# A change to a kernel

A Trainium2 kernel in Tile. Each change is traced through the code before it is run; then its result is given, and at the end why.

## The inputs

From the reference program:

~~~python
D_MODEL = 1024
BATCH = 1
SEQ = 1024
DEPTH = 1
DEC_BATCH = 1
DEC_SEQ = 32
PAST_LEN = 512
CHUNK = 64
RET_HEADS = 4
RET_DK = 128
RET_DV = 128
SB_HEADS = 8
SB_DH = 64
SB_BLOCK = 128
MIX_WIDTH = RET_HEADS * RET_DV + SB_HEADS * SB_DH
N_MEM = 256
MEM_HEADS = 4
MEM_DH = D_MODEL // MEM_HEADS
D_FF = 2816
CONV_W = 3
ROPE_BASE = 10000.0
LN_EPS = 1e-5
RMS_EPS = 1e-6
DN_ALPHA = (2.0 * DEPTH) ** 0.25
DN_BETA = (8.0 * DEPTH) ** -0.25
IN_SIZES = (RET_HEADS * RET_DK, RET_HEADS * RET_DK, RET_HEADS * RET_DV, RET_HEADS * RET_DV,
            SB_HEADS * SB_DH, SB_HEADS * SB_DH, SB_HEADS * SB_DH)
IN_WIDTH = sum(IN_SIZES)
IN_SPLITS = tuple(int(s) for s in np.cumsum(IN_SIZES)[:-1])
kernel_name = "retention_stickbreaking_hybrid_stream_step"
_first_inputs = setup_inputs
_narrow_inputs = setup_inputs
~~~

The reference program's inputs, by name, type and shape:

~~~text
x_prompt: float32 [1, 1024, 1024]
x_sample: float32 [1, 32, 1024]
cache_sb_k: float32 [1, 1, 8, 512, 64]
cache_sb_v: float32 [1, 1, 8, 512, 64]
state_ret: float32 [1, 1, 4, 128, 128]
state_ffn_conv: float32 [1, 1, 2, 5632]
cache_mem_k: float32 [1, 1, 4, 256, 256]
cache_mem_v: float32 [1, 1, 4, 256, 256]
mem_prompt: float32 [1, 256, 1024]
w_in: float32 [1, 1024, 3584]
w_o: float32 [1, 1024, 1024]
ln1_g: float32 [1, 1024]
ln1_b: float32 [1, 1024]
w_q_mem: float32 [1, 1024, 1024]
w_k_mem: float32 [1, 1024, 1024]
w_v_mem: float32 [1, 1024, 1024]
w_o_mem: float32 [1, 1024, 1024]
ln2_g: float32 [1, 1024]
ln2_b: float32 [1, 1024]
w_up: float32 [1, 1024, 5632]
conv_w: float32 [1, 3, 5632]
conv_b: float32 [1, 5632]
w_down: float32 [1, 2816, 1024]
ln3_g: float32 [1, 1024]
ln3_b: float32 [1, 1024]
~~~

## The kernel

This version passes the check below.

~~~python
import math
from contextlib import ExitStack
import numpy as np
import concourse.bass as bass
import concourse.tile as tile
from concourse import mybir
from concourse._compat import with_exitstack
F32 = mybir.dt.float32
F32R = mybir.dt.float32r
AF = mybir.ActivationFunctionType
ALU = mybir.AluOpType
PSUM = bass.MemoryType.PSUM
D = 1024
KT = 8
NP = 1024
NS = 32
NT = NP + NS
NCH = 3
CWS = (384, 384, 288)
CO = (0, 384, 768)
RH = 4
SBH = 8
SDH = 64
PAST = 512
NMEM = 256
MH = 4
MDH = 256
DFF = 2816
NF = DFF // 128
LN_EPS = 1e-5
RMS_EPS = 1e-6
ALPHA = 2.0 ** 0.25
C_COS, C_SIN, C_QD, C_KD, C_MASK, C_INV, C_VAL, C_ID = 0, 576, 1152, 1156, 1160, 1288, 1320, 1352
C_W = 1480
GAMMA = [1.0 - 2.0 ** (-5.0 - h) for h in range(RH)]
def constants():
    pos = np.zeros((128, 9))
    p = np.arange(128)
    for t in range(8):
        pos[:, t] = 128 * t + p
    pos[:, 8] = PAST + p
    inv = (10000.0 ** (-np.arange(64) / 64.0)).astype(np.float32)
    ang = (pos.astype(np.float32)[:, :, None] * inv[None, None, :]).astype(np.float64)
    c = np.zeros((128, C_W), np.float64)
    c[:, C_COS:C_COS + 576] = np.cos(ang).reshape(128, 576)
    c[:, C_SIN:C_SIN + 576] = np.sin(ang).reshape(128, 576)
    for h in range(RH):
        c[:, C_QD + h] = GAMMA[h] ** (p + 1.0)
        c[:, C_KD + h] = GAMMA[h] ** (-(p + 1.0)) * 128.0 ** -0.5
    c[:, C_MASK:C_MASK + 128] = p[None, :] >= p[:, None]
    c[:, C_ID:C_ID + 128] = np.eye(128)
    q = p % 32
    s = np.arange(32)
    c[:, C_INV:C_INV + 32] = s[None, :] >= q[:, None]
    c[:, C_VAL:C_VAL + 32] = s[None, :] < q[:, None]
    return c.astype(np.float32)
@with_exitstack
def trunk(ctx: ExitStack, tc: tile.TileContext, I, O):
    nc = tc.nc
    ET = ctx.enter_context
    dma = nc.sync.dma_start
    dma_out = nc.sync.dma_start
    def pool(name, space=None, side=None):
        kw = {"space": space} if space is not None else {}
        if side:
            kw["side"] = side
        return tc.tile_pool(name=name, bufs=1, reuse_waits="tile", **kw)
    dr = ET(tc.tile_pool(name="dr", bufs=1, space=bass.MemoryType.DRAM))
    qT_s = dr.tile([512, NT], F32, name="qT_s")
    mix_s = dr.tile([8, 128, KT, 128], F32, name="mix_s")
    mixs_s = dr.tile([128, KT, NS], F32, name="mixs_s")
    o_s = dr.tile([8, 128, KT, 128], F32, name="o_s")
    os_s = dr.tile([128, KT, NS], F32, name="os_s")
    x1_s = dr.tile([NT, D], F32, name="x1_s")
    x2_s = dr.tile([NT, D], F32, name="x2_s")
    cpool = ET(tc.tile_pool(name="cpool", bufs=1))
    wp = ET(tc.tile_pool(name="wp", bufs=9))
    rawp = ET(tc.tile_pool(name="rawp", bufs=4))
    xa = ET(tc.tile_pool(name="xa", bufs=1))
    ident = cpool.tile([128, 128], F32, name="ident")
    mhalf = cpool.tile([128, 1], F32, name="mhalf")
    nc.gpsimd.memset(mhalf, -0.5)
    def raw_tile(shape, name):
        return rawp.tile(shape, F32, name=name, tag="raw")
    def split(raw, hi, lo):
        nc.scalar.copy(hi, raw)
        nc.vector.tensor_tensor(out=lo, in0=raw, in1=hi.bitcast(F32), op=ALU.subtract)
    def load_w(src, shape, name):
        raw = raw_tile(shape, "r" + name)
        dma(out=raw, in_=src)
        hi = wp.tile(shape, F32R, name=name + "h", tag="w")
        lo = wp.tile(shape, F32R, name=name + "l", tag="w")
        split(raw, hi, lo)
        return hi, lo
    def rsqrt(out, var, eps):
        nc.gpsimd.tensor_scalar(out=out, in0=var, scalar1=eps, scalar2=None, op0=ALU.add)
        nc.gpsimd.tensor_tensor(out=out, in0=out, in1=mhalf[:out.shape[0]], op=ALU.pow)
    def mm(out, lhsT, rhs, start, stop):
        nc.tensor.matmul(out, lhsT, rhs, start=start, stop=stop)
    def activations(name):
        return [xa.tile([128, KT, 2, w], F32R, name=f"{name}{c}", tag=f"xc{c}") for c, w in enumerate(CWS)]
    def weave(main, side):
        tm, ts = sum(c for c, _ in main), sum(c for c, _ in side)
        side, dm, ds = list(side), 0.0, 0.0
        for c, f in main:
            f()
            dm += c
            while side and ds + 0.5 * side[0][0] <= dm / tm * ts:
                ds += side[0][0]
                side.pop(0)[1]()
        for _, f in side:
            f()
    PARTS = ((0, 3), (3, 6), (6, 8))
    def feat_chunk(acc, wh, wl, X, ks=(0, KT)):
        for k in range(*ks):
            xh, xl = X(k)
            mm(acc, wh[:, k], xh, k == 0, False)
            mm(acc, wh[:, k], xl, False, False)
            mm(acc, wl[:, k], xh, False, k == KT - 1)
    def chunk_of(XC, c):
        return lambda k: (XC[c][:, k, 0], XC[c][:, k, 1])
    def fold_sample(out, acc):
        nc.scalar.copy(out, acc[32:64, :out.shape[1]])
        nc.vector.tensor_tensor(out=out, in0=acc[0:32, :out.shape[1]], in1=out, op=ALU.add)
    ps = ET(tc.tile_pool(name="ps", bufs=2, space=PSUM))
    turns = [0]
    def bank(tag, name, shape=(128, 512)):
        return ps.tile(list(shape), F32, name=name, tag=tag)
    def acc_tile():
        turns[0] += 1
        return bank("pa" if turns[0] % 2 else "pb", "acc")
    RP = ExitStack()
    rp_ = RP.enter_context(pool("rp", side="right"))
    SBP = ExitStack()
    sb = SBP.enter_context(pool("sb"))
    def acc1():
        return bank("pa", "acc1")
    def tr_tile():
        return bank("pc", "tr")
    XC = activations("x")
    def load_x(c, js=range(4)):
        for j in js:
            raw = sb.tile([128, 2, CWS[c]], F32, name=f"rx{c}_{j}", tag="fb"[j % 2], bufs=2)
            dma(out=raw, in_=I[f"xT{c}"][:, 2 * j:2 * j + 2])
            split(raw, XC[c][:, 2 * j:2 * j + 2, 0], XC[c][:, 2 * j:2 * j + 2, 1])
    def qk_chunk(m, w, c):
        st = {}
        def part(p):
            if p == 0:
                st["acc"] = acc1()
            acc = st["acc"]
            feat_chunk(acc[:, :CWS[c]], w[m][0], w[m][1], chunk_of(XC, c), PARTS[p])
            if p == 2:
                ev = rp_.tile([128, 512], F32, name="ev", tag="ev", bufs=2)
                nc.scalar.copy(ev[:, :CWS[c]], acc[:, :CWS[c]])
                dst = qT_s if m < 4 else O["kT"]
                dma_out(out=dst[128 * (m % 4):128 * (m % 4) + 128, CO[c]:CO[c] + CWS[c]], in_=ev[:, :CWS[c]])
        return [(len(range(*PARTS[p])) * 3 * CWS[c] * 0.00042, lambda p=p: part(p)) for p in range(3)]
    first = {}
    raw = raw_tile([128, KT, 128], "rwqk0")
    first[0] = tuple(wp.tile([128, KT, 128], F32R, name="wqk0" + x, tag="w") for x in "hl")
    for j in range(4):
        ks = slice(2 * j, 2 * j + 2)
        dma(out=raw[:, ks], in_=I["wqk"][0, :, ks])
        split(raw[:, ks], first[0][0][:, ks], first[0][1][:, ks])
        load_x(0, (j,))
    first[4] = load_w(I["wqk"][4], [128, KT, 128], "wqk4")
    first[1] = load_w(I["wqk"][1], [128, KT, 128], "wqk1")
    load_x(1)
    first[5] = load_w(I["wqk"][5], [128, KT, 128], "wqk5")
    load_x(2)
    for c in range(NCH):
        for m in (0, 4, 1, 5):
            for _, f in qk_chunk(m, first, c):
                f()
    cst = rp_.tile([128, C_ID], F32, name="cst")
    dma(out=cst, in_=I["consts"][:, 0:C_ID])
    dma(out=ident, in_=I["consts"][:, C_ID:C_ID + 128])
    xs = rp_.tile([128, KT, 64], F32R, name="xs")
    nc.gpsimd.tensor_copy(out=xs.rearrange("p k (a b) -> p k a b", a=2), in_=XC[2][:, :, :, 256:288].bitcast(F32))
    def token_tile(acc, W, t, ks=(0, KT)):
        for k in range(*ks):
            wh, wl = (x[:, k % 2] for x in W[k // 2])
            if t < 8:
                xc, sl = XC[t // 3], slice(128 * (t % 3), 128 * (t % 3) + 128)
                mm(acc, xc[:, k, 0, sl], wh, k == 0, False)
                mm(acc, xc[:, k, 0, sl], wl, False, False)
                mm(acc, xc[:, k, 1, sl], wh, False, k == KT - 1)
            else:
                mm(acc[:64], xs[:, k], wh, k == 0, False)
                mm(acc[:64], xs[:, k], wl, False, k == KT - 1)
    Wv = [load_w(I["wv"][u], [128, 2, 512], f"wv{u}") for u in range(4)]
    for t in range(9):
        acc = acc1()
        token_tile(acc, Wv, t)
        n = 128 if t < 8 else NS
        ev = rp_.tile([128, 512], F32, name="ev", tag="ev", bufs=2)
        if t < 8:
            nc.scalar.copy(ev, acc)
        else:
            fold_sample(ev[:NS], acc)
        dma_out(out=O["v"][128 * t:128 * t + n], in_=ev[:n])
    def retention_weights(h):
        return [load_w(I["wret"][h, u], [128, 2, 512], f"wr{h}_{u}") for u in range(4)]
    RW, RS = {}, {}
    def retention_tile(h, t):
        n = 128 if t < 8 else NS
        st = {}
        def load():
            if t == 8:
                RW[h] = retention_weights(h)
                RS[h, 8] = rp_.tile([128, 128], F32, name="S0", tag="S0", bufs=1)
                dma(out=RS[h, 8], in_=I["state_ret"][h])
        def part(p):
            if p == 0:
                st["acc"] = acc1()
            token_tile(st["acc"], RW[h], t, PARTS[p])
        def post():
            if t < 8:
                src = st["acc"]
            else:
                src = rp_.tile([128, 512], F32, name="ev", tag="ev", bufs=2)
                fold_sample(src[:NS], st["acc"])
            cosb = cst[:n, C_COS + 64 * t:C_COS + 64 * t + 64].unsqueeze(1).broadcast_to([n, 2, 64])
            sinb = cst[:n, C_SIN + 64 * t:C_SIN + 64 * t + 64].unsqueeze(1).broadcast_to([n, 2, 64])
            ra = rp_.tile([128, 2, 2, 64], F32, name="ra", tag="ra", bufs=2)
            rb = rp_.tile([128, 2, 2, 64], F32, name="rb", tag="rb", bufs=1)
            for i, cc in ((0, C_QD), (1, C_KD)):
                v_in = src[:n, 128 * i:128 * i + 128].rearrange("p (a b) -> p a b", a=2)
                sc = cst[:n, cc + h:cc + h + 1]
                nc.vector.scalar_tensor_tensor(out=ra[:n, i], in0=v_in, scalar=sc, in1=cosb,
                                               op0=ALU.mult, op1=ALU.mult)
                nc.vector.scalar_tensor_tensor(out=rb[:n, i], in0=v_in, scalar=sc, in1=sinb,
                                               op0=ALU.mult, op1=ALU.mult)
            sg = rp_.tile([128, 128], F32, name="sg", tag="sg", bufs=2)
            nc.scalar.activation(sg[:n], src[:n, 384:512], AF.Sigmoid)
            vr = rp_.tile([128, 128], F32, name="vr", tag="vr", bufs=2)
            nc.scalar.copy(vr[:n], src[:n, 256:384])
            nc.vector.scalar_tensor_tensor(out=sg[:n], in0=src[:n, 384:512], scalar=math.sqrt(128.0), in1=sg[:n],
                                           op0=ALU.mult, op1=ALU.mult)
            nc.gpsimd.tensor_tensor(out=ra[:n, :, 0], in0=ra[:n, :, 0], in1=rb[:n, :, 1], op=ALU.subtract)
            nc.gpsimd.tensor_tensor(out=ra[:n, :, 1], in0=ra[:n, :, 1], in1=rb[:n, :, 0], op=ALU.add)
            st.update(vr=vr, sg=sg, q=ra[:n, 0].rearrange("p a b -> p (a b)"), k=ra[:n, 1].rearrange("p a b -> p (a b)"))
        def turn():
            tr = tr_tile()
            nc.tensor.transpose(tr[:, 0:n], st["q"], ident[:n, :n])
            nc.tensor.transpose(tr[:, 128:128 + n], st["k"], ident[:n, :n])
            qk = rp_.tile([128, 2, 128], F32, name="qk", tag="qk", bufs=2)
            nc.scalar.copy(qk[:, :, :n], tr[:, 0:256].rearrange("p (a b) -> p a b", a=2)[:, :, :n])
            st.update(qT=qk[:, 0, :n], kT=qk[:, 1, :n])
        def scores():
            rp = bank("pd", "rps")
            mm(rp[:n, 0:n], st["kT"], st["qT"], True, True)
            sm = rp_.tile([128, 128], F32, name="sm", tag="sm", bufs=1)
            nc.vector.tensor_tensor(out=sm[:n, :n], in0=rp[:n, 0:n], in1=cst[:n, C_MASK:C_MASK + n], op=ALU.mult)
            st.update(rp=rp, sm=sm)
        def mix():
            S = RS.get((h, t))
            rp, sm, vr, sg = st["rp"], st["sm"], st["vr"], st["sg"]
            mm(rp[:n, 128:256], sm[:n, :n], vr[:n], True, S is None)
            if S is not None:
                mm(rp[:n, 128:256], st["qT"], S, False, True)
            mm(rp[:, 256:384], st["k"], vr[:n], True, True)
            sq = rp_.tile([128, 128], F32, name="sq", tag="sq", bufs=1)
            ss = rp_.tile([128, 1], F32, name="ss", tag="ss", bufs=2)
            nc.scalar.activation(sq[:n], rp[:n, 128:256], AF.Square, accum_out=ss[:n])
            nc.vector.tensor_tensor(out=sg[:n], in0=rp[:n, 128:256], in1=sg[:n], op=ALU.mult)
            cdec = GAMMA[h] ** n
            S_new = rp_.tile([128, 128], F32, name="S", tag="S", bufs=2)
            if S is None:
                nc.vector.tensor_scalar(out=S_new, in0=rp[:, 256:384], scalar1=cdec, scalar2=None, op0=ALU.mult)
            else:
                nc.gpsimd.tensor_scalar(out=S, in0=S, scalar1=cdec, scalar2=None, op0=ALU.mult)
                nc.vector.scalar_tensor_tensor(out=S_new, in0=rp[:, 256:384], scalar=cdec, in1=S,
                                               op0=ALU.mult, op1=ALU.add)
            RS[h, t + 1] = S_new
            if t >= 7:
                dma_out(out=O["st_p" if t == 7 else "st_s"][h], in_=S_new)
            rsqrt(ss[:n], ss[:n], 128.0 * RMS_EPS)
            nc.scalar.activation(sg[:n], sg[:n], AF.Copy, scale=ss[:n])
        def store():
            tr2 = tr_tile()
            nc.tensor.transpose(tr2[:, 0:n], st["sg"][:n], ident[:n, :n])
            ro = rp_.tile([128, 128], F32, name="ro", tag="ro", bufs=2)
            nc.scalar.copy(ro[:, :n], tr2[:, 0:n])
            dma_out(out=mix_s[t, :, h] if t < 8 else mixs_s[:, h], in_=ro[:, :n])
        return dict(load=load, part=part, post=post, turn=turn, scores=scores, mix=mix, store=store, n=n)
    def retention_steps(tiles):
        T = [retention_tile(h, t) for h, t in tiles]
        N = len(T)
        out = []
        get = lambda i: T[i] if 0 <= i < N else None
        for i in range(N + 2):
            cur, one, two = get(i), get(i - 1), get(i - 2)
            def step(p, cur=cur, one=one, two=two):
                if p == 0:
                    if cur:
                        cur["load"]()
                        cur["part"](0)
                    if two:
                        two["mix"]()
                elif p == 1:
                    if cur:
                        cur["part"](1)
                    if one:
                        one["turn"]()
                    if two:
                        two["store"]()
                else:
                    if cur:
                        cur["part"](2)
                        cur["post"]()
                    if one:
                        one["scores"]()
            for p in range(3):
                out.append((2.0 if cur else 0.4, lambda p=p, step=step: step(p)))
        return out
    def z_tile():
        return bank("pb", "z")
    def pv_tile():
        return bank("pd", "pv")
    def fold_o(pv, e, w):
        ot = sb.tile([128, 256], F32, name="ot", tag="ot", bufs=2)
        sl = slice(64 * e, 64 * e + 64)
        nc.scalar.copy(ot[sl, :w], pv[64:128, :w])
        nc.vector.tensor_tensor(out=ot[sl, :w], in0=pv[0:64, :w], in1=ot[sl, :w], op=ALU.add)
        return ot[sl, :w]
    def dup_load(raw, src):
        dma(out=raw[0:64], in_=src)
        dma(out=raw[64:128], in_=src)
    def stick_head(hd):
        m, e = hd // 2, hd % 2
        rows = slice(64 * hd, 64 * hd + 64)
        H, F, AT = {}, {}, {}
        def prepare():
            qr = raw_tile([128, NP], f"qr{hd}")
            dup_load(qr, qT_s[rows, 0:NP])
            kr = raw_tile([128, NP], f"kr{hd}")
            dup_load(kr, O["kT"][rows, 0:NP])
            vr = raw_tile([128, 8, 64], f"vr{hd}")
            dma(out=vr, in_=O["v"][0:NP, rows].rearrange("(t p) d -> p t d", p=128))
            q = sb.tile([128, NP], F32R, name="sq_", tag="sbq", bufs=2)
            nc.scalar.copy(q, qr)
            nc.vector.tensor_tensor(out=q[64:128], in0=qr[64:128], in1=q[64:128].bitcast(F32), op=ALU.subtract)
            kh = sb.tile([128, 1088], F32R, name="kh", tag="kst", bufs=3)
            kl = sb.tile([128, 1088], F32R, name="kl", tag="kst", bufs=3)
            split(kr, kh[:, :NP], kl[:, :NP])
            v = sb.tile([128, 10, 128], F32R, name="v", tag="sbv", bufs=2)
            split(vr, v[:, 0:8, 0:64], v[:, 0:8, 64:128])
            H.update(q=q, kh=kh, kl=kl, v=v)
        def score(i):
            q, kh, kl = H["q"], H["kh"], H["kl"]
            w = 128 * (i + 1)
            npc = (w + 511) // 512
            pw = max(w // npc, 256)
            f = sb.tile([128, NP], F32, name="f", tag="f", bufs=2)
            b = sb.tile([128, NP], F32, name="b", tag="b", bufs=2)
            for pc in range(npc - 1, -1, -1):
                z = z_tile()
                c0 = pc * pw
                c1 = min(c0 + pw, w)
                mm(z[:, :pw], q[:, 128 * i:128 * i + 128], kh[:, c0:c0 + pw], True, False)
                mm(z[:, :pw], q[:, 128 * i:128 * i + 128], kl[:, c0:c0 + pw], False, True)
                nc.scalar.activation(f[:, c0:c1], z[:, :c1 - c0], AF.Sigmoid, scale=-0.125)
                nc.scalar.activation(b[:, c0:c1], z[:, :c1 - c0], AF.Sigmoid, scale=0.125)
            dg = slice(128 * i, w)
            nc.gpsimd.affine_select(out=f[:, dg], in_=f[:, dg], pattern=[[-1, 128]], compare_op=ALU.is_gt,
                                    fill=1.0, base=0, channel_multiplier=1)
            nc.gpsimd.affine_select(out=b[:, dg], in_=b[:, dg], pattern=[[-1, 128]], compare_op=ALU.is_gt,
                                    fill=0.0, base=0, channel_multiplier=1)
            nc.vector.tensor_tensor_scan(out=f[:, :w][:, ::-1], data0=f[:, :w][:, ::-1], data1=f[:, :w][:, ::-1],
                                         initial=1.0, op0=ALU.mult, op1=ALU.bypass)
            nc.vector.tensor_tensor(out=b[:, :w - 1], in0=b[:, :w - 1], in1=f[:, 1:w], op=ALU.mult)
            F[i] = b
        def turn(i, g):
            half = i % 2
            if half == 0 and g == 0:
                for gg in range((i + 5) // 4):
                    AT[gg] = tuple(sb.tile([128, 4, 256], F32R, name=x, tag="at", bufs=4) for x in ("ath", "atl"))
                jz = i + 1
                for x in AT[jz // 4]:
                    nc.gpsimd.memset(x[:, jz % 4, 0:128].bitcast(F32), 0.0)
            j0, j1 = 4 * g, min(4 * g + 4, i + 1)
            tr = tr_tile()
            for j in range(j0, j1):
                nc.tensor.transpose(tr[:, 128 * (j - j0):128 * (j - j0) + 128], F[i][:, 128 * j:128 * j + 128], ident)
            src = tr[:, :128 * (j1 - j0)].rearrange("p (a b) -> p a b", b=128)
            ah, al = AT[g]
            dsl = slice(128 * half, 128 * half + 128)
            split(src, ah[:, 0:j1 - j0, dsl], al[:, 0:j1 - j0, dsl])
        def value(i):
            pv = pv_tile()
            for j in range(i + 1):
                ah, al = AT[j // 4]
                mm(pv[:, :256], H["v"][:, j], ah[:, j % 4], j == 0, False)
                mm(pv[:, :256], H["v"][:, j], al[:, j % 4], False, j == i)
            o = fold_o(pv, e, 256)
            dma_out(out=mix_s[i - 1:i + 1, 64 * e:64 * e + 64, 4 + m].rearrange("t p c -> p t c"),
                    in_=o.rearrange("p (t c) -> p t c", t=2))
        blocks = []
        for i in range(8):
            tv = [(0.7 * min(4, i + 1 - 4 * g), lambda i=i, g=g: turn(i, g)) for g in range((i + 4) // 4)]
            if i % 2:
                tv.append((0.25 * (i + 1), lambda i=i: value(i)))
            blocks.append(((0.6 * (i + 1), lambda i=i: score(i)), tv))
        return (2.0, prepare), blocks
    NK = PAST + NS
    def stick_sample(m):
        H = {}
        def prepare():
            kr = raw_tile([128, 2, NK], f"ckr{m}")
            for half in range(2):
                hs = slice(64 * half, 64 * half + 64)
                dma(out=kr[hs, :, 0:PAST], in_=I["ck"][m])
                dma(out=kr[hs, :, PAST:NK], in_=O["kT"][128 * m:128 * m + 128, NP:NT].rearrange("(e d) t -> d e t", e=2))
            qr = sb.tile([128, 2, NS], F32, name="qrs", tag="qrs", bufs=1)
            for half in range(2):
                dma(out=qr[64 * half:64 * half + 64], in_=qT_s[128 * m:128 * m + 128, NP:NT].rearrange("(e d) t -> d e t", e=2))
            vr = raw_tile([128, 5, 2, 64], f"cvr{m}")
            dma(out=vr[:, 0:4].rearrange("p t e d -> p t (e d)"), in_=I["cv"][m])
            dma(out=vr[:NS, 4].rearrange("p e d -> p (e d)"), in_=O["v"][NP:NT, 128 * m:128 * m + 128])
            kh = sb.tile([128, 2, NK], F32R, name="kh", tag="kst", bufs=3)
            kl = sb.tile([128, 2, NK], F32R, name="kl", tag="kst", bufs=3)
            split(kr, kh, kl)
            v = sb.tile([128, 5, 2, 128], F32R, name="v", tag="sbv", bufs=2)
            split(vr[:, 0:4], v[:, 0:4, :, 0:64], v[:, 0:4, :, 64:128])
            split(vr[:NS, 4], v[:NS, 4, :, 0:64], v[:NS, 4, :, 64:128])
            q = sb.tile([128, 2, 64], F32R, name="qs", tag="qs", bufs=1)
            nc.gpsimd.memset(q.bitcast(F32), 0.0)
            for e in range(2):
                qe = q[:, e, 32 * e:32 * e + 32]
                nc.scalar.copy(qe, qr[:, e])
                nc.vector.tensor_tensor(out=qe[64:128], in0=qr[64:128, e], in1=qe[64:128].bitcast(F32), op=ALU.subtract)
            H.update(kh=kh, kl=kl, v=v, q=q)
        def score():
            q, kh, kl = H["q"], H["kh"], H["kl"]
            f = sb.tile([128, NP], F32, name="f", tag="f", bufs=2)
            b = sb.tile([128, NP], F32, name="b", tag="b", bufs=2)
            for c0, cw in ((0, PAST), (PAST, NS)):
                z = z_tile()
                for e in range(2):
                    mm(z[:64, :cw], q[:, e], kh[:, e, c0:c0 + cw], e == 0, False)
                    mm(z[:64, :cw], q[:, e], kl[:, e, c0:c0 + cw], False, e == 1)
                nc.scalar.activation(f[:64, c0:c0 + cw], z[:64, :cw], AF.Sigmoid, scale=-0.125)
                nc.scalar.activation(b[:64, c0:c0 + cw], z[:64, :cw], AF.Sigmoid, scale=0.125)
            nc.vector.tensor_tensor(out=f[:64, PAST:NK], in0=f[:64, PAST:NK], in1=cst[:64, C_INV:C_INV + 32], op=ALU.max)
            nc.gpsimd.tensor_tensor(out=b[:64, PAST:NK], in0=b[:64, PAST:NK], in1=cst[:64, C_VAL:C_VAL + 32], op=ALU.mult)
            nc.vector.tensor_tensor_scan(out=f[:64, :NK][:, ::-1], data0=f[:64, :NK][:, ::-1], data1=f[:64, :NK][:, ::-1],
                                         initial=1.0, op0=ALU.mult, op1=ALU.bypass)
            nc.vector.tensor_tensor(out=b[:64, :NK - 1], in0=b[:64, :NK - 1], in1=f[:64, 1:NK], op=ALU.mult)
            H["b"] = b
        def turn():
            b = H["b"]
            tr = tr_tile()
            ah = sb.tile([128, 5, 64], F32R, name="ath", tag="at", bufs=4)
            al = sb.tile([128, 5, 64], F32R, name="atl", tag="at", bufs=4)
            for j in range(5):
                cw = 128 if j < 4 else NS
                nc.tensor.transpose(tr[:cw, 64 * j:64 * j + 64], b[:64, 128 * j:128 * j + cw], ident[:64, :64])
            split(tr[:, 0:256].rearrange("p (a b) -> p a b", b=64), ah[:, 0:4], al[:, 0:4])
            split(tr[:NS, 256:320], ah[:NS, 4], al[:NS, 4])
            H.update(ah=ah, al=al)
        def value():
            v, ah, al = H["v"], H["ah"], H["al"]
            pv = pv_tile()
            for j in range(5):
                n = 128 if j < 4 else NS
                vj = v[:n, j].rearrange("p e d -> p (e d)")
                mm(pv[:64, :256], ah[:n, j], vj, j == 0, False)
                mm(pv[:64, :256], al[:n, j], vj, False, j == 4)
            o = sb.tile([NS, 2, 64], F32, name="os", tag="os", bufs=1)
            for e in range(2):
                rows = slice(32 * e, 32 * e + 32)
                nc.scalar.copy(o[:, e], pv[rows, 128 * e + 64:128 * e + 128])
                nc.vector.tensor_tensor(out=o[:, e], in0=pv[rows, 128 * e:128 * e + 64], in1=o[:, e], op=ALU.add)
            H["o"] = o
        def store():
            tr = tr_tile()
            nc.tensor.transpose(tr[:, :NS], H["o"].rearrange("p e d -> p (e d)"), ident[:NS, :NS])
            ot = sb.tile([128, 256], F32, name="ot", tag="ot", bufs=2)
            nc.scalar.copy(ot[:, :NS], tr[:, :NS])
            dma_out(out=mixs_s[:, 4 + m], in_=ot[:, :NS])
        return (2.0, prepare), [((2.5, score), [(1.5, turn), (1.5, value), (0.3, store)])]
    def stick_steps():
        jobs = []
        for m in range(4):
            jobs += [stick_head(2 * m), stick_head(2 * m + 1), stick_sample(m)]
        out = [jobs[0][0]]
        pending = []
        for n, (_, blocks) in enumerate(jobs):
            for i, (score, rest) in enumerate(blocks):
                out.append(score)
                out += pending
                pending = rest
                if i == max(0, len(blocks) - 4) and n + 1 < len(jobs):
                    out.append(jobs[n + 1][0])
        return out + pending
    QW = {}
    def load_qk(m):
        QW[m] = load_w(I["wqk"][m], [128, KT, 128], f"wqk{m}")
    main = []
    for m in (2, 6, 3, 7):
        main.append((0.01, lambda m=m: load_qk(m)))
        for c in range(NCH):
            main += qk_chunk(m, QW, c)
    ret = retention_steps([(h, t) for h in range(RH) for t in (8, 0, 1, 2, 3, 4, 5, 6, 7)])
    NEND = 3 * 31
    weave(main + ret[:NEND], stick_steps())
    SBP.close()
    a8 = ET(tc.tile_pool(name="a8", bufs=8, reuse_waits="tile"))
    def load_wo(src, name, k, in_w=False):
        if in_w:
            return load_w(src[128 * k:128 * k + 128], [128, D], f"{name}{k}")
        raw = raw_tile([128, D], f"r{name}{k}")
        dma(out=raw, in_=src[128 * k:128 * k + 128])
        w = a8.tile([128, 2, D], F32R, name=f"{name}{k}", tag="a8")
        split(raw, w[:, 0], w[:, 1])
        return w[:, 0], w[:, 1]
    WO = [load_wo(I["wo"], "wo", k) for k in range(KT)]
    for _, f in ret[NEND:]:
        f()
    RP.close()
    def layer_norm(p, r, n, g, b, out, junk=None, halves=1):
        rs = p.tile([128, 1], F32, name="rs", tag="rs", bufs=3)
        if junk is None:
            st = p.tile([128, 2, 6], F32, name="st", tag="st", bufs=3)
            for s in range(2):
                nc.vector.bn_stats(out=st[:n, s], in_=r[:n, 512 * s:512 * s + 512])
            mv = p.tile([128, 2], F32, name="mv", tag="mv", bufs=3)
            nc.vector.bn_aggr(out=mv[:n], in_=st[:n])
            shift, op = mv[:n, 0:1], ALU.subtract
            rsqrt(rs[:n], mv[:n, 1:2], LN_EPS)
        else:
            mv = p.tile([128, 2], F32, name="mv", tag="mv", bufs=3)
            nc.scalar.activation(junk[:n, :D], r[:n], AF.Copy, scale=-1.0 / D, accum_out=mv[:n, 0:1])
            shift, op = mv[:n, 0:1], ALU.add
            nc.scalar.activation(junk[:n, :D], r[:n], AF.Square, bias=shift, accum_out=mv[:n, 1:2])
            nc.gpsimd.tensor_scalar(out=mv[:n, 1:2], in0=mv[:n, 1:2], scalar1=1.0 / D, scalar2=None, op0=ALU.mult)
            rsqrt(rs[:n], mv[:n, 1:2], LN_EPS)
        nc.vector.scalar_tensor_tensor(out=r[:n], in0=r[:n], scalar=shift, in1=g[:n], op0=op, op1=ALU.mult)
        for s in range(halves):
            cs = slice(D // halves * s, D // halves * (s + 1))
            nc.vector.scalar_tensor_tensor(out=out[:n, cs], in0=r[:n, cs], scalar=rs[:n], in1=b[:n, cs],
                                           op0=ALU.mult, op1=ALU.add)
    def load_gb(t, i):
        for j, nm in enumerate(("g", "b")):
            dma(out=t[:, j], in_=I[f"ln{i}_{nm}"].partition_broadcast(128))
        return t[:, 0], t[:, 1]
    def out_proj(p, W, src, src_s, resid, lni, XT, x_out, m_slot):
        g, b = load_gb(p.tile([128, 2, D], F32, name="gb"), lni)
        def transposes(t, n, r):
            off = 128 * (t % 3) if t < 8 else 256
            dst = XT[min(t // 3, 2)]
            for gq in range(2):
                tr = bank("pc", "trx", (128, 4, 128))
                for j in range(4):
                    k = 4 * gq + j
                    nc.tensor.transpose(tr[:, j, :n], r[:n, 128 * k:128 * k + 128], ident[:n, :n])
                ks = slice(4 * gq, 4 * gq + 4)
                split(tr[:, :, :n], dst[:, ks, 0, off:off + n], dst[:, ks, 1, off:off + n])
        pending = None
        for t in (0, 1, 2, 3, 4, 5, 8, 6, 7):
            n = 128 if t < 8 else NS
            rows = slice(128 * t, 128 * t + n)
            mr = raw_tile([128, KT, n], f"mr{lni}_{t}")
            dma(out=mr, in_=src[t] if t < 8 else src_s)
            xr = raw_tile([128, D], f"xr{lni}_{t}")
            dma(out=xr[:n], in_=resid[rows])
            mh, ml, both = m_slot(n)
            split(mr, mh, ml)
            r = p.tile([128, D], F32, name="r", tag="r", bufs=3)
            for s in range(2):
                cs = slice(512 * s, 512 * s + 512)
                acc = acc_tile()
                for k in range(KT):
                    wh, wl = W[k]
                    if t < 8:
                        mm(acc, mh[:, k], wh[:, cs], k == 0, False)
                        mm(acc, mh[:, k], wl[:, cs], False, False)
                        mm(acc, ml[:, k], wh[:, cs], False, k == KT - 1)
                    else:
                        mm(acc[:64], both[:, k], wh[:, cs], k == 0, False)
                        mm(acc[:64], both[:, k], wl[:, cs], False, k == KT - 1)
                if t < 8:
                    nc.vector.scalar_tensor_tensor(out=r[:, cs], in0=xr[:, cs], scalar=ALPHA, in1=acc,
                                                   op0=ALU.mult, op1=ALU.add)
                else:
                    fold_sample(r[:NS, cs], acc)
                    nc.vector.scalar_tensor_tensor(out=r[:NS, cs], in0=xr[:NS, cs], scalar=ALPHA, in1=r[:NS, cs],
                                                   op0=ALU.mult, op1=ALU.add)
            if pending:
                transposes(*pending)
            layer_norm(p, r, n, g, b, r)
            dma_out(out=x_out[rows], in_=r[:n])
            pending = (t, n, r)
        transposes(*pending)
    def w_slots(n):
        if n == 128:
            return tuple(wp.tile([128, KT, 128], F32R, name=x, tag="w") for x in ("mh", "ml")) + (None,)
        both = wp.tile([128, KT, 64], F32R, name="ms", tag="w")
        return both[:, :, 0:32], both[:, :, 32:64], both
    def a8_slots(n):
        if n == 128:
            x = a8.tile([128, 2, KT, 128], F32R, name="mhl", tag="a8")
            return x[:, 0], x[:, 1], None
        both = a8.tile([128, KT, 64], F32R, name="ms", tag="a8")
        return both[:, :, 0:32], both[:, :, 32:64], both
    X1 = activations("x1")
    with pool("p2", side="right") as p2:
        out_proj(p2, WO, mix_s, mixs_s, I["x"], 1, X1, x1_s, w_slots)
    MT = []
    def mem_t(k):
        return MT[k // 4][0][:, k % 4], MT[k // 4][1][:, k % 4]
    def load_mem_t(g):
        raw = raw_tile([128, 4, NMEM], f"rmt{g}")
        dma(out=raw, in_=I["memT"][g])
        x = a8.tile([128, 2, 4, NMEM], F32R, name=f"mta{g}", tag="a8")
        split(raw, x[:, 0], x[:, 1])
        return x[:, 0], x[:, 1]
    P3 = ExitStack()
    p3 = P3.enter_context(pool("p3", side="right"))
    def kv_store(acc, dst_h, dst_l, out):
        ev = p3.tile([128, 256], F32, name="ev3", tag="ev3", bufs=2)
        nc.scalar.copy(ev, acc)
        nc.vector.tensor_copy(out=dst_h, in_=ev)
        nc.vector.tensor_tensor(out=dst_l, in0=ev, in1=dst_h.bitcast(F32), op=ALU.subtract)
        dma_out(out=out, in_=ev)
    def acc3():
        return bank("pa", "acc3")
    def memory_kv(h):
        st = {}
        def keys(d, p):
            if d == 0 and p == 0:
                st["kv"] = KV[h] = a8.tile([128, 2, 4, 256], F32R, name="kv", tag="a8")
            kv = st["kv"]
            m = 2 * h + d
            if p == 0:
                st["w"] = load_w(I["wkm"][m], [128, KT, 128], f"wkm{m}")
                st["acc"] = acc3()
            acc = st["acc"]
            feat_chunk(acc[:, :NMEM], *st["w"], mem_t, (4 * p, 4 * p + 4))
            if p == 1:
                kv_store(acc[:, :NMEM], kv[:, 0, d], kv[:, 1, d], O["mkT"][128 * m:128 * m + 128])
        def values(u, t):
            if u == 0 and t == 0:
                st["accs"] = [acc3(), acc3()]
            accs, kv = st["accs"], st["kv"]
            if t == 0:
                st["w"] = load_w(I["wvm"][h, u], [128, 4, 256], f"wvm{h}_{u}")
            wh, wl = st["w"]
            for j in range(4):
                k = 4 * u + j
                mh, ml = (x[:, 128 * t:128 * t + 128] for x in mem_t(k))
                mm(accs[t][:, :256], mh, wh[:, j], k == 0, False)
                mm(accs[t][:, :256], mh, wl[:, j], False, False)
                mm(accs[t][:, :256], ml, wh[:, j], False, k == KT - 1)
            if u == 1:
                kv_store(accs[t][:, :256], kv[:, 0, 2 + t], kv[:, 1, 2 + t],
                         O["mv"][128 * t:128 * t + 128, MDH * h:MDH * h + MDH])
        return ([(1.3, lambda d=d, p=p: keys(d, p)) for d in range(2) for p in range(2)],
                [(1.3, lambda u=u, t=t: values(u, t)) for u in range(2) for t in range(2)])
    def cached_kv(h):
        raw = raw_tile([128, 4, 256], f"ckv{h}")
        dma(out=raw[:, 0:2], in_=I["cmk"][h])
        dma(out=raw[:, 2:4], in_=I["cmv"][h].rearrange("(t p) d -> p t d", p=128))
        kv = a8.tile([128, 2, 4, 256], F32R, name="kvs", tag="a8")
        split(raw, kv[:, 0], kv[:, 1])
        return kv
    KV, KVS, QM, WQ = {}, {}, {}, {}
    def q_chunk(h, c):
        st = {}
        def half(d, p):
            if p == 0 and c == 0:
                WQ[h, d] = load_w(I["wqm"][2 * h + d], [128, KT, 128], f"wqm{h}_{d}")
            if d == 0 and p == 0:
                QM[h, c] = a8.tile([128, 2, 2, CWS[c]], F32R, name="qm", tag="a8")
            q = QM[h, c]
            if p == 0:
                st["acc"] = acc3()
            acc = st["acc"]
            feat_chunk(acc[:, :CWS[c]], *WQ[h, d], chunk_of(X1, c), PARTS[p])
            if p == 2:
                split(acc[:, :CWS[c]], q[:, d, 0], q[:, d, 1])
        return [(len(range(*PARTS[p])) * 3 * CWS[c] * 0.00042, lambda d=d, p=p: half(d, p))
                for d in range(2) for p in range(3)]
    def memory_steps(h, tiles):
        sample = tiles[0] == 8
        w = NS if sample else 128 * len(tiles)
        T, st = {}, {}
        def scores(ti):
            t = tiles[ti]
            n = 128 if t < 8 else NS
            if ti == 0:
                st["kv"] = KVS[h] if sample else KV[h]
                st["pT"] = p3.tile([128, 2, 2, 384], F32R, name="pT", tag="pT", bufs=2)
            kv = st["kv"]
            c = min(t // 3, 2)
            off = 128 * t - CO[c]
            cs = slice(off, off + n)
            q = QM[h, c]
            sc = bank("pb", "sc", (128, 256))
            for d in range(2):
                mm(sc[:n], q[:, d, 0, cs], kv[:, 0, d], d == 0, False)
                mm(sc[:n], q[:, d, 0, cs], kv[:, 1, d], False, False)
                mm(sc[:n], q[:, d, 1, cs], kv[:, 0, d], False, d == 1)
            mx = p3.tile([128, 1], F32, name="mx", tag="mx", bufs=3)
            nc.vector.reduce_max(out=mx[:n], in_=sc[:n], axis=mybir.AxisListType.X)
            nc.vector.tensor_scalar(out=mx[:n], in0=mx[:n], scalar1=-0.0625, scalar2=None, op0=ALU.mult)
            ex = p3.tile([128, 256], F32, name="ex", tag="ex", bufs=3)
            sm = p3.tile([128, 1], F32, name="sm3", tag="sm3", bufs=3)
            nc.scalar.activation(ex[:n], sc[:n], AF.Exp, scale=0.0625, bias=mx[:n], accum_out=sm[:n])
            nc.vector.reciprocal(out=sm[:n], in_=sm[:n])
            nc.vector.tensor_scalar(out=ex[:n], in0=ex[:n], scalar1=sm[:n], scalar2=None, op0=ALU.mult)
            T[ti] = ex
        def turn(ti):
            n = 128 if tiles[ti] < 8 else NS
            pT = st["pT"]
            tr = bank("pc", "tr3", (128, 2, 128))
            for j in range(2):
                nc.tensor.transpose(tr[:, j, :n], T[ti][:n, 128 * j:128 * j + 128], ident[:n, :n])
            split(tr[:, :, :n], pT[:, 0, :, 128 * ti:128 * ti + n], pT[:, 1, :, 128 * ti:128 * ti + n])
        def values(m):
            kv, pT = st["kv"], st["pT"]
            if sample:
                if m == 0:
                    ov = bank("pd", "ov", (128, 256))
                    for j in range(2):
                        mm(ov[:NS], pT[:, 0, j, :NS], kv[:, 0, 2 + j], j == 0, False)
                        mm(ov[:NS], pT[:, 0, j, :NS], kv[:, 1, 2 + j], False, False)
                        mm(ov[:NS], pT[:, 1, j, :NS], kv[:, 0, 2 + j], False, j == 1)
                    ex = p3.tile([128, 256], F32, name="ex", tag="ex", bufs=3)
                    nc.scalar.copy(ex[:NS], ov[:NS])
                    st["ov"] = ex
                else:
                    tr = bank("pc", "tr3", (128, 2, NS))
                    for j in range(2):
                        nc.tensor.transpose(tr[:, j], st["ov"][:NS, 128 * j:128 * j + 128], ident[:NS, :NS])
                    ot = p3.tile([128, 2, 384], F32, name="ot3", tag="ot3", bufs=1)
                    nc.scalar.copy(ot[:, :, :NS], tr)
                    dma_out(out=os_s[:, 2 * h:2 * h + 2], in_=ot[:, :, :NS])
                return
            if m == 0:
                st["ot"] = p3.tile([128, 2, 384], F32, name="ot3", tag="ot3", bufs=1)
            ot = st["ot"]
            ov = bank("pd", "ov", (128, 384))
            ms = slice(128 * m, 128 * m + 128)
            for j in range(2):
                mm(ov[:, :w], kv[:, 0, 2 + j, ms], pT[:, 0, j, :w], j == 0, False)
                mm(ov[:, :w], kv[:, 0, 2 + j, ms], pT[:, 1, j, :w], False, False)
                mm(ov[:, :w], kv[:, 1, 2 + j, ms], pT[:, 0, j, :w], False, j == 1)
            nc.scalar.copy(ot[:, m, :w], ov[:, :w])
            dma_out(out=o_s[tiles[0]:tiles[-1] + 1, :, 2 * h + m].rearrange("t p c -> p t c"),
                    in_=ot[:, m, :w].rearrange("p (t c) -> p t c", c=128))
        return ([(0.65, lambda i=i: scores(i)) for i in range(len(tiles))],
                [(0.25, lambda i=i: turn(i)) for i in range(len(tiles))],
                [(0.003 * w, lambda m=m: values(m)) for m in range(2)])
    def cache_step(h):
        KVS[h] = cached_kv(h)
    def attention_of(h, c):
        if c < 2:
            sc, tu, va = memory_steps(h, (3 * c, 3 * c + 1, 3 * c + 2))
            return [sc[0], sc[1], tu[0], sc[2], tu[1], tu[2]] + va
        s0, t0, v0 = memory_steps(h, (8,))
        sc, tu, va = memory_steps(h, (6, 7))
        return [(0.1, lambda: cache_step(h)), s0[0], sc[0], t0[0], sc[1], tu[0], v0[0], tu[1], v0[1]] + va
    MKV = [memory_kv(h) for h in range(MH)]
    for _, f in q_chunk(0, 0) + q_chunk(0, 1):
        f()
    MT += [load_mem_t(g) for g in range(2)]
    for _, f in MKV[0][0] + MKV[0][1]:
        f()
    side, WM = attention_of(0, 0) + attention_of(0, 1), []
    for h in range(MH):
        for c in range(NCH):
            if h == 0 and c < 2:
                continue
            main = q_chunk(h, c)
            if h == 0:
                main += MKV[1][0] + MKV[1][1]
            elif c < 2 and h + 1 < MH:
                main += MKV[h + 1][c]
            weave(main, side)
            side = attention_of(h, c)
            if h == MH - 1:
                WM += [load_wo(I["wom"], "wom", k, k > 4) for k in ((0, 1), (2, 3), (4, 5, 6, 7))[c]]
    for _, f in side:
        f()
    P3.close()
    X2 = activations("x2")
    with pool("p3b", side="right") as p3b:
        out_proj(p3b, WM, o_s, os_s, x1_s, 2, X2, x2_s, a8_slots)
    p4 = ET(pool("p4", side="right"))
    UW = NT + 4
    HW = NT + 2
    cw = p4.tile([128, 2 * NF, 4], F32, name="cw")
    dma(out=cw, in_=I["conv"])
    cstate = p4.tile([128, 2 * NF, 2], F32, name="cstate")
    dma(out=cstate, in_=I["cstate"])
    cout = p4.tile([128, 2 * NF, 4], F32, name="cout")
    ACC = [a8.tile([128, 2, D], F32, name=f"accd{i}", tag="a8") for i in range(5)]
    def conv_half(m):
        wh, wl = load_w(I["wup"][m], [128, KT, 128], f"wup{m}")
        u = p4.tile([128, UW], F32, name="u", tag="u", bufs=2)
        nc.gpsimd.memset(u[:, 0:2], 0.0)
        nc.gpsimd.tensor_copy(out=u[:, NP + 2:NP + 4], in_=cstate[:, m])
        for c in range(NCH):
            acc = acc_tile()
            feat_chunk(acc[:, :CWS[c]], wh, wl, chunk_of(X2, c))
            np_ = min(CWS[c], NP - CO[c])
            nc.scalar.copy(u[:, 2 + CO[c]:2 + CO[c] + np_], acc[:, :np_])
            if c == 2:
                nc.scalar.copy(u[:, NP + 4:UW], acc[:, np_:CWS[c]])
        nc.gpsimd.tensor_copy(out=cout[:, m, 0:2], in_=u[:, NP:NP + 2])
        nc.gpsimd.tensor_copy(out=cout[:, m, 2:4], in_=u[:, UW - 2:UW])
        cv = p4.tile([128, HW], F32, name="cv", tag="cv", bufs=2)
        nc.vector.tensor_scalar(out=cv, in0=u[:, 2:UW], scalar1=cw[:, m, 2:3], scalar2=cw[:, m, 3:4],
                                op0=ALU.mult, op1=ALU.add)
        nc.vector.scalar_tensor_tensor(out=cv, in0=u[:, 1:UW - 1], scalar=cw[:, m, 1:2], in1=cv,
                                       op0=ALU.mult, op1=ALU.add)
        nc.vector.scalar_tensor_tensor(out=cv, in0=u[:, 0:UW - 2], scalar=cw[:, m, 0:1], in1=cv,
                                       op0=ALU.mult, op1=ALU.add)
        return cv
    HID, WD = {}, {}
    def gate(i, ca):
        nc.scalar.activation(ca, ca, AF.Silu)
    def hidden(i, ca, cg):
        nc.vector.tensor_tensor(out=ca, in0=ca, in1=cg, op=ALU.mult)
        if i < NF - 1:
            hid = a8.tile([128, 2, NP], F32R, name="hid", tag="a8")
        else:
            hid = xa.tile([128, 2, NP], F32R, name="hid", tag="xc0")
        hs = p4.tile([128, 64], F32R, name="hs", tag="hs", bufs=4)
        split(ca[:, :NP], hid[:, 0], hid[:, 1])
        split(ca[:, NP + 2:HW], hs[:, 0:32], hs[:, 32:64])
        HID[i] = (hid, hs)
    def down(tiles, t, first, banks=("pd", "pc")):
        n = 128 if t < 8 else NS
        if first:
            xr = raw_tile([128, D], f"x2r{t}")
            dma(out=xr[:n], in_=x2_s[128 * t:128 * t + n])
        for s in range(2):
            dn = bank(banks[s], "dn")
            cs = slice(512 * s, 512 * s + 512)
            for i in tiles:
                wh, wl = WD[i]
                hid, hs = HID[i]
                if t < 8:
                    ts_ = slice(128 * t, 128 * t + 128)
                    mm(dn, hid[:, 0, ts_], wh[:, cs], i == tiles[0], False)
                    mm(dn, hid[:, 0, ts_], wl[:, cs], False, False)
                    mm(dn, hid[:, 1, ts_], wh[:, cs], False, i == tiles[-1])
                else:
                    mm(dn[:64], hs, wh[:, cs], i == tiles[0], False)
                    mm(dn[:64], hs, wl[:, cs], False, i == tiles[-1])
            a = ACC[t // 2][:n, t % 2, cs]
            if first:
                nc.vector.scalar_tensor_tensor(out=a, in0=xr[:n, cs], scalar=ALPHA, in1=dn[:n], op0=ALU.mult, op1=ALU.add)
            else:
                nc.vector.tensor_tensor(out=a, in0=dn[:n], in1=a, op=ALU.add)
            if t == 8:
                fs = p4.tile([128, 512], F32, name="fs", tag="fs", bufs=1)
                nc.scalar.copy(fs[:NS], dn[32:64])
                nc.vector.tensor_tensor(out=a, in0=a, in1=fs[:NS], op=ALU.add)
    def load_wd(i):
        WD[i] = load_w(I["wdown"][128 * i:128 * i + 128], [128, D], f"wd{i}")
    pending = None
    for i in range(NF):
        ca = conv_half(i)
        gate(i, ca)
        if pending:
            for t in range(9):
                down(pending, t, pending[0] == 0)
            pending = None
        cg = conv_half(NF + i)
        hidden(i, ca, cg)
        load_wd(i)
        if i % 2 and i < NF - 3:
            pending = (i - 1, i)
    dma_out(out=O["cout"], in_=cout)
    g3, b3 = load_gb(xa.tile([128, 2, D], F32, name="gb3", tag="xc1"), 3)
    for j, t in enumerate((8, 0, 1, 2, 3, 4, 5, 6, 7)):
        n = 128 if t < 8 else NS
        down(tuple(range(NF - 4, NF)), t, False, (("pd", "pc"), ("pa", "pb"))[j % 2])
        a = ACC[t // 2][:, t % 2]
        junk = p4.tile([128, HW], F32, name="junk", tag="cv", bufs=2) if t in (8, 0, 1, 2, 3, 4, 5) else None
        nh = 2 if t == 7 else 1
        layer_norm(p4, a, n, g3, b3, a, junk, nh)
        for s in range(nh):
            cs = slice(D // nh * s, D // nh * (s + 1))
            dma_out(out=O["y"][128 * t:128 * t + n, cs], in_=a[:n, cs])
OUTS = {"y": (NT, D), "kT": (512, NT), "v": (NT, 512), "st_p": (RH, 128, 128), "st_s": (RH, 128, 128),
        "cout": (128, 2 * NF, 4), "mkT": (D, NMEM), "mv": (NMEM, D)}
def lay_out(i):
    a = {k: np.asarray(v) for k, v in i.items()}
    c = np.ascontiguousarray
    x = np.concatenate([a["x_prompt"][0], a["x_sample"][0]], 0)
    w_in = a["w_in"][0]
    def kblocks(w, kk, nb):
        K, N = w.shape
        return c(w.reshape(K // (128 * kk), kk, 128, N // nb, nb).transpose(3, 0, 2, 1, 4))
    def mtiles(w):
        return kblocks(w, 8, 128)[:, 0]
    r = w_in[:, :2048].reshape(D, 4, RH, 128).transpose(0, 2, 1, 3).reshape(D, 2048)
    ck = a["cache_sb_k"][0, 0].reshape(4, 2, PAST, SDH)
    cv = a["cache_sb_v"][0, 0].reshape(4, 2, 4, 128, SDH)
    cmk = a["cache_mem_k"][0, 0]
    conv = np.concatenate([a["conv_w"][0], a["conv_b"]], 0)
    return {
        "consts": constants(),
        "x": x,
        **{f"xT{j}": c(x.T[:, CO[j]:CO[j] + CWS[j]].reshape(KT, 128, CWS[j]).transpose(1, 0, 2)) for j in range(NCH)},
        "wv": kblocks(w_in[:, 3072:], 2, 512)[0],
        "wqk": mtiles(w_in[:, 2048:3072]),
        "wret": kblocks(r, 2, 512),
        "ck": c(ck.transpose(0, 3, 1, 2)),
        "cv": c(cv.transpose(0, 3, 2, 1, 4).reshape(4, 128, 4, 128)),
        "state_ret": c(a["state_ret"][0, 0]),
        "memT": c(a["mem_prompt"][0].T.reshape(2, 4, 128, NMEM).transpose(0, 2, 1, 3)),
        "wkm": mtiles(a["w_k_mem"][0]),
        "wvm": kblocks(a["w_v_mem"][0], 4, 256),
        "wo": c(a["w_o"][0]),
        "wqm": mtiles(a["w_q_mem"][0]),
        "cmk": c(cmk.transpose(0, 2, 1).reshape(MH, 2, 128, NMEM).transpose(0, 2, 1, 3)),
        "cmv": c(a["cache_mem_v"][0, 0]),
        "wom": c(a["w_o_mem"][0]),
        "wup": mtiles(a["w_up"][0]),
        "wdown": c(a["w_down"][0]),
        "conv": c(conv.reshape(4, 2 * NF, 128).transpose(2, 1, 0)),
        "cstate": c(a["state_ffn_conv"][0, 0].reshape(2, 2 * NF, 128).transpose(2, 1, 0)),
        **{f"ln{j}_{s}": c(a[f"ln{j}_{s}"][0]) for j in (1, 2, 3) for s in "gb"},
    }
def gather(r):
    c = np.ascontiguousarray
    kT = r["kT"].reshape(SBH, SDH, NT).transpose(0, 2, 1)
    v = r["v"].reshape(NT, SBH, SDH).transpose(1, 0, 2)
    co = r["cout"].transpose(2, 1, 0).reshape(4, 2 * DFF)
    mk = r["mkT"].reshape(MH, MDH, NMEM).transpose(0, 2, 1)
    mv = r["mv"].reshape(NMEM, MH, MDH).transpose(1, 0, 2)
    out = (r["y"][None, :NP], r["y"][None, NP:], kT[None, None, :, :NP], v[None, None, :, :NP],
           r["st_p"][None, None], co[None, None, :2], mk[None, None], mv[None, None],
           kT[None, None, :, NP:], v[None, None, :, NP:], r["st_s"][None, None], co[None, None, 2:])
    return tuple(c(o) for o in out)
def build(nc, arrays):
    I = {k: nc.dram_tensor("in_" + k, v.shape, F32, kind="ExternalInput").ap() for k, v in arrays.items()}
    O = {k: nc.dram_tensor("out_" + k, s, F32, kind="ExternalOutput").ap() for k, s in OUTS.items()}
    with tile.TileContext(nc) as tc:
        trunk(tc, I, O)
def kernel(**inputs):
    import concourse.bacc as bacc
    from concourse.bass_utils import run_bass_kernel_spmd
    nc = bacc.Bacc("TRN2", target_bir_lowering=False, num_devices=1)
    arrays = lay_out(inputs)
    build(nc, arrays)
    r = run_bass_kernel_spmd(nc, [{"in_" + k: v for k, v in arrays.items()}], core_ids=[0])
    return gather({k: r.results[0]["out_" + k] for k in OUTS})
~~~

## The check

Each version is built for the chip and then run in the instruction-level simulator with its race detector on. The run must end, and the outputs must be finite and agree with the reference within bounds. A version can fail by a data race, a semaphore race, a deadlock, NaN or inf, wrong values, a read of memory that it has not written, or a refusal by the build. The simulator fills memory that was never written with NaN and refuses most reads of bytes that still belong to an earlier tile. Tile gives a tile its slot at its first write; tiles of one tag take their slots in the order in which the code first writes them, while other ready work may be reordered; a deadlock over slots is found when the kernel is built.

## Change 1, to the kernel above

~~~diff
--- before.py
+++ after.py
@@ -486,15 +486,15 @@
         for m in range(4):
             jobs += [stick_head(2 * m), stick_head(2 * m + 1), stick_sample(m)]
         out = [jobs[0][0]]
-        pending = []
+        turns, late = [], []
         for n, (_, blocks) in enumerate(jobs):
             for i, (score, rest) in enumerate(blocks):
                 out.append(score)
-                out += pending
-                pending = rest
+                out += late + turns
+                turns, late = (rest, []) if i % 2 == 0 or len(blocks) == 1 else (rest[:-1], rest[-1:])
                 if i == max(0, len(blocks) - 4) and n + 1 < len(jobs):
                     out.append(jobs[n + 1][0])
-        return out + pending
+        return out + late + turns
     QW = {}
     def load_qk(m):
         QW[m] = load_w(I["wqk"][m], [128, KT, 128], f"wqk{m}")
~~~

### Trace

1. The diff has one hunk, in `stick_steps`.
- `pending` is replaced by `turns, late`, and the list now emits `score`, then `late + turns`.
- For odd `i` of a head, `rest[-1:]` is `value(i)`. It is held back one further block, while `rest[:-1]` (the turns) keeps its place.
- Touched: the dicts `AT`, `H` and `F`, the tags "at" (bufs=4), "sbv" (bufs=2), "pd", "pc" and "ot", and the DRAM tile `mix_s`. No shape, operand or semaphore changes.

2. The new order within one head. The emission uses the values set on the previous trip.
- i=0: score0; turns=tv0, late=[].
- i=1: score1, tv0; turns=turns1, late=[value1].
- i=2: score2, then `late + turns` = value1, turns1.
- `turns` and `late` are assigned on the same trip and emitted together on the next one. So step 1 is wrong about the delay: value(1) is not held a block longer. It is emitted in the same block as before, but ahead of turn(1, 0) instead of after it.
- Old order at i=2: score2, turn(1,0), value1. New order: score2, value1, turn(1,0).
- After i=2, which is even, `late` is reset to [] and turns=tv2.

3. Does value(1) trace at all? It reads `ah, al = AT[j // 4]` for j=0,1, so it needs AT[0].
- turn(0,0) allocates under `if half == 0 and g == 0`, with `range((i + 5) // 4)` = range(1), so AT[0] exists.
- Middle trip: value(3) needs AT[0], allocated by turn(2,0) with range(7//4=1). value(5) needs j//4 in {0,1}, and turn(4,0) allocates range(9//4=2).
- Last trip: value(7) needs {0,1}, and turn(6,0) allocates range(11//4=2).
- `H["v"]` comes from `prepare`, which is emitted earlier. No key is missing, so Python tracing goes through.

4. Who writes the bytes that value(1) reads? The read is `mm(pv[:, :256], H["v"][:, j], ah[:, j % 4], j == 0, False)`, all 256 columns of slot j of a `[128, 4, 256]` tile.
- turn(0,0): half=0, `dsl` = 0:128, j0=0, j1=1. `split` writes ah[:, 0, 0:128] and al[:, 0, 0:128].
- The memset has jz=1: `x[:, jz % 4, 0:128]` zeroes slot 1, columns 0:128.
- Columns 128:256 of slots 0 and 1 are written only by turn(1,0), with half=1, `dsl` = 128:256, j1=2.
- In the new order turn(1,0) is traced after value(1). The first matmul of value(1) therefore reads ah[:, 0, 128:256] before any write to those bytes.

5. Could dependency tracking reverse this? Tile records hazards in trace order. The read in value(1) is traced first, so the later `split` in turn(1,0) is a write after a read and waits for the matmul. The two accesses are ordered, which rules out a data race, but they are ordered the wrong way on every schedule.

6. What do those bytes hold?
- For head 0, block 1, `ath` and `atl` are the first two tiles of tag "at". Each takes 4×256×4 = 4096 bytes per partition in pool `sb`.
- The x staging in `sb` uses tags "f" and "b", which are separate slots, so these "at" slots have never been written in columns 128:256. The simulator holds NaN there.
- The read is of memory never written. If it were let through, pv[:, 128:256] would be NaN. That NaN would pass through `fold_o` into `mix_s[1]`, and from there into `out_proj` and `y`.
- For value(3), turn(2,0) allocates the third and fourth "at" tiles, which are also fresh in 128:256.
- For value(5), turn(4,0) allocates four tiles that reuse all four slots. Columns 128:256 of the reused slots of tiles 1 and 2 hold what turn(1,0) wrote for the earlier tile, and those of tiles 3 and 4 hold what turn(3,0) wrote. value(5) reads ah[:, 0, 128:256] from such a slot. That is a read of bytes that still belong to an earlier tile, which the simulator refuses outright.

7. Is there a deadlock over slots?
- "at": value(i) and turn(i,g) for odd i allocate nothing in "at". The allocation at the next even turn still follows all readers and writers of the old tiles.
- "pd": `pv_tile` is taken slightly earlier and is released by `fold_o` within the same step. The weave points shift with the reordered costs, but at most one retention `rps` tile is held between `scores` and `mix`, and in `step(2)` the previous `mix` has already been emitted. Two slots cover one `rps` plus `pv`.
- "pc" tiles live within a single step.
- Tags "f", "b" and "sbv" keep their block positions. No cycle is found.

8. The sample job has `len(blocks) == 1`, so `rest` stays whole: turn, value, store in order. At the head-to-sample boundary, score is followed by value7 and then turns7, which is the same fault as in step 4. The final `out + late + turns` has late=[], since the last job is a sample.

9. Weighing. The build should succeed, as no operand, space or slot cycle changes. The first fault met is in head 0: value(1) reads `ath[:, 0, 128:256]` before turn(1,0) writes it, on every schedule. It is either flagged there as an unwritten read or carried on as NaN. By value(5) the read hits an earlier tile's bytes and is refused before any output is compared. The forecast is a read of unwritten or stale memory, with NaN on the way as the second possibility.

Verdict before the run: it reads memory that it has not written, or goes out of bounds (chance of passing: 2 in 100).

### Result

The version read memory that it had not written, or went out of bounds.

~~~text
RuntimeError: Attempt to read data for sbuf tensor ath_851 (id: 84) accessed memory that's partially uninitialized
~~~

## Trying a fix

Step 4 found this fault: the refused tensor `ath_851` (id 84) is an `ath` tile, "partially uninitialized" because `value(1)` reads all 256 columns before `turn(1, 0)` writes 128:256. Step 2 names the origin, `late` emitted together with its block's `turns`; a repair must lag it one block.

~~~diff
--- before.py
+++ after.py
@@ -487,10 +487,11 @@
             jobs += [stick_head(2 * m), stick_head(2 * m + 1), stick_sample(m)]
         out = [jobs[0][0]]
-        turns, late = [], []
+        turns, late, held = [], [], []
         for n, (_, blocks) in enumerate(jobs):
             for i, (score, rest) in enumerate(blocks):
                 out.append(score)
                 out += late + turns
-                turns, late = (rest, []) if i % 2 == 0 or len(blocks) == 1 else (rest[:-1], rest[-1:])
+                cut = len(rest) - 1 if i % 2 and i + 1 < len(blocks) else len(rest)
+                late, turns, held = held, rest[:cut], rest[cut:]
                 if i == max(0, len(blocks) - 4) and n + 1 < len(jobs):
                     out.append(jobs[n + 1][0])
~~~

`value(1)` now follows `score(3)`, after `turn(1, 0)` and before `turn(2, 0)` replaces `AT`; values 3 and 5 likewise. `value(7)` stays directly behind its turns, so the next `prepare` still finds the older "sbv" tile's last read already traced. The new risk is the shifted weave around "pd" and "at", but each new "at" group still follows the old group's last value. A pass is likely. Chance of passing: 90 in 100.

The patched version passed the check.

The run confirms that lagging `value(i)` by one block removes the refused read, though the patched version was not run on a chip. The patch cures the fault: values 1, 3 and 5 follow their writing turns and now get the extra block of delay, which change 1 itself never gave them. It gives no delay to `value(7)`, which returns to its original place in each head; no run shows that it had to. The try is too strict in "a repair must lag it one block": by the code, `out += turns + late` would also put each value behind its turns, but that is the order of the original kernel, without any delay.

## Why change 1 failed

The check's rule decides: bytes that no instruction has written may not be read by a matmul such as those of `value(1)`. The order that breaks it comes from the code.

In the original kernel `tv.append` puts value last in `rest`, and `pending` kept that order, so each value followed its own turns.

By the code, a chip would be harmed too: leftover SBUF bytes would enter the matmul and spoil the odd token tiles of `mix_s` (not run).

The trace in hindsight. The forecast was right. Step 4 decided it, on the order found in step 2.

Step 1 is false in "held back one further block": under the change value(i) stays in the same block and moves ahead of turn(i, g). Step 2 corrected this. The counts of step 3 (1, 1, 2, 2) and the 4096 bytes of step 6 recount correctly.

The result settles the doubt of steps 6 and 9: the read is refused as partly uninitialized, not carried on as NaN. It also bears out step 7, as the build found no slot cycle. The stale read at value(5) was never reached, and the patched version does not have it.

To carry over. When a change reorders a list of deferred steps, run the bookkeeping variables by hand until their pattern repeats, and also across the boundary from one job to the next, and write out the emitted order. Then check that every column a moved reader touches is written under that tile's name by a step emitted earlier.
